# A change to a kernel

A Trainium2 kernel in Tile for eight cores. Each change is traced through the code before it is run; then its result is given, and at the end why.

## The inputs

From the reference program:

~~~python
D_MODEL = 1024
BATCH = 1
SEQ = 512
DEPTH = 1
D_MIX = D_MODEL
POOL_WIDTH = D_MIX // 4
POOL_WINDOWS = (2, 4, 8, 16)
POOL_GROUP = POOL_WIDTH // len(POOL_WINDOWS)
ATT_WIDTH = D_MIX - POOL_WIDTH
HEAD_DIM = 64
N_ATT_HEADS = ATT_WIDTH // HEAD_DIM
DILATED_GROUPS = ((128, 1), (512, 4), (2048, 16))
ATT_BLOCK = 128
N_BUCKETS = 32
MAX_DISTANCE = 2048
N_EXPERTS = 32
TOP_K = 4
D_FF = D_MODEL
SWIGLU_LIMIT = 7.0
SWIGLU_ALPHA = 1.702
MOE_BLOCK = 128
RMS_EPS = 1e-5
NEG_INF = -1e30
kernel_name = 'hybrid_pool_dilated_attn_moe'
_drawn_inputs = setup_float32
def setup_float32(seed: int = 0) -> dict:
    key = jax.random.key(0)
    ks = jax.random.split(key, 16)
    f32 = jnp.float32
    n_in = POOL_WIDTH + 3 * ATT_WIDTH
    nrm = lambda k, shape, scale: jax.random.normal(k, shape, f32) * scale
    return {
        'x': jax.random.normal(ks[0], (BATCH, SEQ, D_MODEL), f32),
        'norm1_g': 1.0 + nrm(ks[1], (DEPTH, D_MODEL), 0.05),
        'w_in': nrm(ks[2], (DEPTH, D_MODEL, n_in), D_MODEL ** -0.5),
        'pool_w': nrm(ks[3], (DEPTH, len(POOL_WINDOWS), POOL_GROUP, POOL_GROUP), POOL_GROUP ** -0.5),
        'pool_scale': 1.0 + nrm(ks[4], (DEPTH, POOL_WIDTH), 0.1),
        'rel_bias': nrm(ks[5], (N_BUCKETS, N_ATT_HEADS), 0.5),
        'w_out': nrm(ks[6], (DEPTH, D_MIX, D_MODEL), D_MIX ** -0.5),
        'norm2_g': 1.0 + nrm(ks[7], (DEPTH, D_MODEL), 0.05),
        'router_w': nrm(ks[8], (DEPTH, D_MODEL, N_EXPERTS), D_MODEL ** -0.5),
        'router_b': nrm(ks[9], (DEPTH, N_EXPERTS), 0.01),
        'w_gate_up': nrm(ks[10], (DEPTH, N_EXPERTS, D_MODEL, 2 * D_FF), D_MODEL ** -0.5),
        'b_gate_up': nrm(ks[11], (DEPTH, N_EXPERTS, 2 * D_FF), 0.02),
        'w_down': nrm(ks[12], (DEPTH, N_EXPERTS, D_FF, D_MODEL), D_FF ** -0.5),
        'b_down': nrm(ks[13], (DEPTH, N_EXPERTS, D_MODEL), 0.02),
        'final_g': 1.0 + nrm(ks[14], (D_MODEL,), 0.05),
    }
def setup_float32(seed=0):
    import zlib
    import numpy as np
    out = dict(_drawn_inputs(seed))
    spreads = {}
    factors = {'b_gate_up': 5.538, 'b_down': 6.299}
    for name, (base, spread) in spreads.items():
        noise = np.random.default_rng([zlib.crc32(name.encode()), seed]).standard_normal(out[name].shape)
        drawn = base * np.exp(spread * noise) if base else spread * noise
        out[name] = __import__('jax').numpy.asarray(drawn.astype(out[name].dtype))
    for name, factor in factors.items():
        out[name] = (out[name] * factor).astype(out[name].dtype)
    return out
def setup_inputs():
    return {k: jnp.asarray(v).astype(jnp.bfloat16) for k, v in setup_float32(0).items()}
~~~

## The kernel

This version passes the check below. Parts that the changes do not touch are left out, as marked.

~~~python
import math
from contextlib import ExitStack
import ml_dtypes
import numpy as np
import concourse.bass as bass
import concourse.tile as tile
from concourse import mybir
from concourse.kernels.custom_comms.operand import get_peer_info
from concourse.libnrt import ArmIdentity
BF = mybir.dt.bfloat16
F32 = mybir.dt.float32
HF = mybir.dt.float16
ALU = mybir.AluOpType
ACT = mybir.ActivationFunctionType
AX = mybir.AxisListType
G8 = [list(range(8))]
CORES = ("core_a", "core_b", "hbm")
CAP = 64
EPS = 1e-5
NEG = -30000.0
WBUFS = 13
DEPTH = 4
N0, N1 = 18, 22
BUCKET_STARTS = [*range(16), 16, 22, 30, 40, 54, 73, 99, 134, 182, 246, 332, 450]
def input_shard_spec():
    return {
        "w_gate_up": (None, CORES, None, None),
        "b_gate_up": (None, CORES, None),
        "w_down": (None, CORES, None, None),
    }
def _bf(a):
    return np.asarray(a, np.float32).astype(ml_dtypes.bfloat16)
# ... lines 33 to 41 left out
        mult = (delta <= 128) + (delta % 4 == 0) + (delta % 16 == 0)
# ... lines 43 to 64 left out
def _const_bf():
    eye = np.eye(128, dtype=np.float32)
    tri = np.zeros((128, 128), np.float32)
    one = np.zeros((128, 128), np.float32)
    for k in range(64):
        one[k, :] = 1.0
        for m in range(128):
            tri[k, m] = 1.0 if k < m % 64 else 0.0
    iota = np.broadcast_to(np.arange(1, CAP + 1, dtype=np.float32)[None], (128, CAP))
    return _bf(np.concatenate([eye, eye[::-1], tri, one, iota], axis=1))
def kernel(tc, ins, outs):
    with ExitStack() as es:
        _Kernel(tc, ins, outs, es).run()
class _Kernel:
    def __init__(self, tc, ins, outs, es):
        self.tc, self.nc, self.ins, self.out = tc, tc.nc, ins, outs[0]
        self.pool = es.enter_context(tc.sbuf_pool(name="main", bufs=1))
        self.wp = es.enter_context(tc.sbuf_pool(name="wts", bufs=1))
        self.psp = es.enter_context(tc.psum_pool(name="ps", bufs=1))
        self.drp = es.enter_context(tc.tile_pool(name="dr", bufs=1, space=bass.MemoryType.DRAM))
    def T(self, shape, dt, name, **kw):
        return self.pool.tile(shape, dt, name=name, **kw)
    def PS(self, dt=F32, last=False):
        return self.psp.tile([128, 512 if dt == F32 else 1024], dt, tag="pl" if last else "ps", bufs=1 if last else 7, name="ps")
    def run(self):
        with self.tc.manual_schedule(engines={mybir.EngineType.PE, mybir.EngineType.SP, mybir.EngineType.Pool}):
            self.body()
    def exchange(self, dst, src, **pattern):
        tc = self.tc
        with tc.collective(replica_groups=G8, shared_outs=[dst], sems=1) as cc:
            (s0,) = cc.sems
            inc = cc.remote_dma_broadcast_einops(dst, src, remote_sem=s0, **pattern)
            cc.wait_inc(s0, inc, acquire=[dst])
    def stream(self):
        ins = self.ins
        for i in range(16):
            e, j = divmod(i, 4)
            t = self.gu[e, j] = self.wp.tile([128, 8, 2, 256], BF, tag="w", bufs=WBUFS, name="gu")
# ... lines 103 to 106 left out
        for i in range(8):
            q, e2 = divmod(i, 2)
            t = self.wp.tile([128, 2, 8, 256], BF, tag="w", bufs=WBUFS, name="wd")
            for ee in range(2):
# ... lines 111 to 113 left out
                for fh in range(2):
                    yield self.wdma(t[:, ee, 4 * fh:4 * fh + 4, :], src[:, 4 * fh:4 * fh + 4, q * 256:(q + 1) * 256])
    def weights(self, upto, after=None):
        while len(self.wq) < upto and next(self.wgen, None) is not None:
            if after is not None:
                self.dep(self.wq[-1], after.ins, "turn")
                after = None
    def dep(self, later, earlier, reason):
        self.tc.add_manual_dep(later, earlier.name, mybir.DependencyInfo(mybir.DependencyClass.Sync, mybir.DependencyReason.DATA), reason=reason)
    def wdma(self, dst, src):
        d = self.nc.sync.dma_start(out=dst, in_=src)
        if len(self.wq) >= DEPTH:
            self.dep(d.ins, self.wq[-DEPTH], "pace")
        self.wq.append(d.ins)
        return d
    def body(self):
        tc, nc, ins, out = self.tc, self.nc, self.ins, self.out
        T, PS = self.T, self.PS
        PE, DVE, SC, POOL, SP = nc.tensor, nc.vector, nc.scalar, nc.gpsimd, nc.sync
        self.gu, self.wd, self.wq, self.wgen = {}, {}, [], self.stream()
        SLOW = dict(allow_slow_non_contiguous=True)
        cbf_d = nc.inline_tensor(_const_bf(), name="cbf")
        oh_d = nc.inline_tensor(_bias_rows(), name="onehot")
        band_d = nc.inline_tensor(_pool_bands(), name="bands")
        def ids(eng):
            pid = eng.partition_id()
            grp = eng.snap(pid // 2)
            odd = eng.snap(pid % 2)
            return pid, grp, odd, eng.snap(grp * 3 + odd * 2), eng.snap(grp * 3 + 1)
# ... lines 143 to 151 left out
        SC.dma_start(out=cbf[:], in_=cbf_d[:, :])
        rowsb = T([8, 128], BF, "rowsb")
        SC.dma_start(out=rowsb[0:8, :], in_=ins["norm1_g"][0].rearrange("(k p) -> k p", p=128))
# ... lines 155 to 157 left out
        ident, flip, tri, ones = (cbf[:, 128 * n:128 * n + 128] for n in range(4))
        iota = cbf[:, 512:512 + CAP]
# ... lines 160 to 162 left out
        for o, src, n in ((0, hA * 64 + 256, 64), (64, hB * 64 + 256, 64), (128, hA * 64 + 1024, 64), (192, hB * 64 + 1024, 64),
                          (256, hA * 64 + 1792, 64)):
            SP.dma_start(out=wraw[:, :, o:o + n], in_=win[:, :, bass.ds(src, n)])
        ppid, pgrp, podd, pA, pB = ids(POOL)
        POOL.dma_start(out=lw[0:32, 0:1], in_=ins["rel_bias"][:, bass.ds(pA, 1)], **SLOW)
        POOL.dma_start(out=lw[0:32, 1:2], in_=ins["rel_bias"][:, bass.ds(pB, 1)], **SLOW)
        oh = T([34, 640], BF, "oh")
        POOL.dma_start(out=oh[:], in_=oh_d[:, :])
# ... lines 171 to 174 left out
        pfill = PS(last=True)
        def fill(n, cols=512, bank=pfill):
            for _ in range(n):
                PE.matmul(bank[:, :cols], wz[:, 0:128], wz[:, :cols], start=True, stop=True)
# ... lines 179 to 186 left out
        bline = self.drp.tile([2, 640], HF, name="bline")
        line = T([2, 640], HF, "line")
# ... lines 189 to 206 left out
        SP.dma_start(out=bline[:], in_=line[:])
        for o, src, n in ((320, hB * 64 + odd * 32 + 1792, 32), (352, grp * 64, 64)):
# ... lines 209 to 211 left out
        SP.dma_start(out=tab[:], in_=bass.AP(tensor=bline[:].tensor, offset=0, ap=[[1, 128], [640, 2], [1, 512]]))
# ... lines 213 to 221 left out
        POOL.dma_start(out=band[:], in_=band_d[bass.ds(ppid, 1)].rearrange("a p b t -> p (a b) t"))
        plw = T([64, 32], BF, "plw")
        POOL.dma_start(out=plw[:], in_=ins["pool_w"][0][bass.ds(pgrp, 1), :, bass.ds(podd * 32, 32)].rearrange("a p d -> p (a d)"), **SLOW)
        pscb = T([128, 1], BF, "pscb")
        DVE.memset(pscb[:], 1.0)
        POOL.dma_start(out=pscb[96:128, :], in_=ins["pool_scale"][0, bass.ds(ppid * 32, 32)].rearrange("(p a) -> p a", a=1), **SLOW)
# ... lines 228 to 232 left out
        SP.dma_start(out=wos[0:64, :, 0, :], in_=wo2[0])
        SP.dma_start(out=wos[0:64, :, 1, :], in_=wo2[2])
        SP.dma_start(out=wos[64:96, :, 0, :], in_=wo2[1, 0:32])
        SP.dma_start(out=wos[64:96, :, 1, :], in_=wo2[1, 32:64])
        SP.dma_start(out=wo[96:128, :, :], in_=wod[0:256, :].rearrange("(r c) n -> c r n", c=32))
# ... lines 238 to 240 left out
        gfb = T([128, 512], BF, "gfb")
# ... lines 242 to 247 left out
        POOL.dma_start(out=rows2[64:72, :], in_=ins["norm2_g"][0].rearrange("(k p) -> k p", p=128))
        POOL.dma_start(out=rows2[0:64, :], in_=ins["b_gate_up"][0].rearrange("e (f p) -> (e f) p", p=128))
        POOL.dma_start(out=rw[:], in_=ins["router_w"][0].rearrange("(k p) e -> p k e", p=128))
        rb = T([128, 32], BF, "rb")
        POOL.dma_start(out=rb[:], in_=ins["router_b"][0].partition_broadcast(128))
        bdn = T([32, 1024], BF, "bdn")
        POOL.dma_start(out=bdn[:], in_=ins["b_down"][0])
# ... lines 255 to 258 left out
        every = T([128, 8, 512], BF, "every", tag="s2")
        gall = T([128, 8, 4], BF, "gall")
        rall = T([128, 8, 1], F32, "rall")
        block = ExitStack()
# ... lines 263 to 282 left out
        def scores(n):
# ... lines 284 to 295 left out
            DVE.reciprocal(rl[:], ll[:])
            DVE.tensor_scalar(pr[:, :w], pr[:, :w], rl[:], None, op0=ALU.mult)
            st[n] = pr
        def transposes(n):
            i, h = items[n]
            w = 128 * (i + 1)
            pr = st[n]
            pt = PS(HF)
            for j in range(i + 1):
                PE.transpose(pt[:, j * 128:(j + 1) * 128], pr[:, j * 128:(j + 1) * 128], identh[:])
            pts = T([128, 512], HF, "pts", bufs=3)
            (DVE.tensor_copy if h else SC.copy)(pts[:, :w], pt[:, :w])
            st[n] = pts
        def values(n):
            i, h = items[n]
            dv = slice(0, 64) if h == 0 else slice(64, 96)
            for j in range(i + 1):
                PE.matmul(mix[dv, i * 128:(i + 1) * 128], vu[:, j, dv], st[n][:, j * 128:(j + 1) * 128], start=j == 0, stop=j == i)
        mine = T([128, 8, 64], HF, "mine")
        mixv = mix[:].rearrange("p (s t) -> p s t", s=8)
        def evac(i):
            DVE.tensor_scalar(mine[:, 2 * i:2 * i + 2, :], mixv[:, 2 * i:2 * i + 2, :], psc[:], None, op0=ALU.mult)
        def vproj(ih):
            ps = PS()
            for ii in range(2):
                i = 2 * ih + ii
                for k in range(8):
                    PE.matmul(ps[:, ii * 160:ii * 160 + 160], hT[:, k, i * 128:(i + 1) * 128], wraw[:, k, 256:416], start=k == 0, stop=k == 7)
            DVE.tensor_tensor(vu[:, 2 * ih:2 * ih + 2, :], ps[:, 0:320].rearrange("p (a b) -> p a b", a=2),
                              rs[:, 2 * ih:2 * ih + 2].unsqueeze(2).to_broadcast([128, 2, 160]), op=ALU.mult)
        vproj(0)
        for n in range(2):
# ... lines 328 to 332 left out
        for i in range(4):
            PE.matmul(psb[0:64, i * 128:(i + 1) * 128], vu[:, i, 96:160], band[:, 0 if i == 0 else 1, :], start=True, stop=i == 0)
            if i:
                PE.matmul(psb[0:64, i * 128:(i + 1) * 128], vu[:, i - 1, 96:160], band[:, 2, :], start=False, stop=True)
        pooled = T([64, 512], HF, "pooled")
        SC.copy(pooled[:], psb[0:64, :])
        for n in range(8):
            transposes(n)
            fill(2, 256)
            if n + 4 < 8:
                scores(n + 4)
            if n == 1:
                PE.matmul(mix[96:128, :], plw[:], pooled[:], start=True, stop=True, tile_position=(0, 96))
            if n:
                values(n - 1)
# ... lines 348 to 350 left out
        evac(0)
        fill(4)
        send0 = cc.remote_dma_broadcast_einops(rec[:], mine[:], remote_sem=cc.sems[0], rearrange="R P S F -> S P R F")
        cc.wait_inc(cc.sems[0], send0, acquire=[rec[:]])
        self.weights(N1, cc.last_trigger)
        pair = T([128, 2, 64], F32, "pair")
        POOL.tensor_tensor(pair[:, 0, :], identf[:, 0:64], identf[:, 64:128], op=ALU.add)
        POOL.tensor_scalar(pair[:, 0, :], pair[:, 0, :], 1.0 / 1024.0, None, op0=ALU.mult)
        POOL.tensor_copy(pair[:, 1, :], pair[:, 0, :])
        pairv = pair[:].rearrange("p a b -> p (a b)")
        prow = PS(BF)
        PE.transpose(prow[:, 0:72], rows2[:], ident[0:72, 0:72])
        cols = T([128, 72], F32, "cols")
        SC.copy(cols[:], prow[:, 0:72])
        upb = T([128, 4, 8], F32, "upb")
        POOL.tensor_scalar(upb[:], cols[:, 0:64].rearrange("p (e g f) -> p e g f", g=2, f=8)[:, :, 1, :], 1.0, None, op0=ALU.add)
        rwg = T([128, 8, 32], F32, "rwg")
        POOL.tensor_tensor(rwg[:], rw[:], cols[:, 64:72].unsqueeze(2).to_broadcast([128, 8, 32]), op=ALU.mult)
        px = [PS(), PS()]
        for c in range(2):
            for r in range(8):
                for h in range(2):
                    PE.matmul(px[c][64 * h:64 * h + 64, 0:256], rec[:, r, :], wo[:, r, 512 * h + 256 * c:512 * h + 256 * c + 256], start=r == 0, stop=False)
            PE.matmul(px[c][:, 0:256], ident, xo[:, 256 * c:256 * c + 256], start=False, stop=True)
        x2 = T([128, 512], F32, "x2")
        junk2 = T([128, 512], BF, "junk2")
        def rstd_of(cols_, name):
            pp = PS()
            for n_, c_ in enumerate(cols_):
                PE.matmul(pp[:, 0:1], pairv, c_, start=n_ == 0, stop=n_ == len(cols_) - 1)
            s2 = T([128, 1], F32, name + "m")
            DVE.tensor_scalar(s2[:], pp[:, 0:1], EPS, None, op0=ALU.add)
            r_ = T([128, 1], F32, name + "r")
            POOL.tensor_tensor(r_[:], s2[:], mhalf[:], op=ALU.pow)
            return r_
        s1 = T([128, 2], F32, "n2s")
        SC.activation(junk2[:, 0:256], px[0][:, 0:256], ACT.Square, accum_out=s1[:, 0:1])
        DVE.tensor_copy(x2[:, 0:256], px[0][:, 0:256])
        SC.activation(junk2[:, 256:512], px[1][:, 0:256], ACT.Square, accum_out=s1[:, 1:2])
        DVE.tensor_copy(x2[:, 256:512], px[1][:, 0:256])
        pxt = PS()
        for c in range(2):
            PE.transpose(pxt[:, c * 128:(c + 1) * 128], x2[:, c * 128:(c + 1) * 128], identf[:])
        rstd2 = rstd_of([s1[:, 0:1], s1[:, 1:2]], "n2")
        h2 = T([128, 512], BF, "h2")
        DVE.scalar_tensor_tensor(h2[:], x2[:], rstd2[:], g2b[:], op0=ALU.mult, op1=ALU.mult)
        send1 = cc.remote_dma_broadcast_einops(every[:], h2[:], remote_sem=cc.sems[1], repeat="R p f -> S p R f")
        for c in range(2, 4):
            PE.transpose(pxt[:, c * 128:(c + 1) * 128], x2[:, c * 128:(c + 1) * 128], identf[:])
        x2t = T([128, 512], F32, "x2t", tag="hn", bufs=2)
        SC.copy(x2t[:], pxt[:])
        plg = PS()
        for kk in range(8):
            h, c = kk // 4, kk % 4
            for dup in range(2):
                PE.matmul(plg[64 * dup:64 * dup + 64, 0:32], x2t[:, c * 128 + 64 * h:c * 128 + 64 * h + 64], rwg[:, kk, :], start=kk == 0, stop=kk == 7)
        lg = T([128, 32], F32, "lg")
        DVE.scalar_tensor_tensor(lg[:], plg[:, 0:32], rstd2[:], rb[:], op0=ALU.mult, op1=ALU.add)
        v8 = T([128, 8], F32, "v8")
        DVE.max(v8[:], lg[:])
        nv = T([128, 1], F32, "nv")
        DVE.tensor_scalar(nv[:], v8[:, 0:1], -1.0, None, op0=ALU.mult)
        ex = T([128, 32], F32, "ex")
        SC.activation(ex[:], lg[:], ACT.Exp, bias=nv[:])
        em = T([128, 32], F32, "em")
        es_ = T([128, 1], F32, "es_")
        DVE.scalar_tensor_tensor(em[:], lg[:], v8[:, 3:4], ex[:], op0=ALU.is_ge, op1=ALU.mult, accum_out=es_[:])
        er = T([128, 1], F32, "er")
        DVE.reciprocal(er[:], es_[:])
        gates = T([128, 8, 4], BF, "gates")
        DVE.tensor_scalar(gates[:], em[:].rearrange("p (s e) -> p s e", s=8), er[:], None, op0=ALU.mult)
        send2 = cc.remote_dma_broadcast_einops(gall[:], gates[:], remote_sem=cc.sems[2], rearrange="R P S F -> S P R F")
        cc.wait_inc(cc.sems[1], send1, acquire=[every[:]])
        cc.wait_inc(cc.sems[2], send2, acquire=[gall[:]])
        gates_sent = cc.last_trigger
        x2b = T([128, 512], F32, "x2b", tag="junk", bufs=2)
        fill(5)
        pgt = PS(BF)
        PE.transpose(pgt[0:32, 0:128], gates[:].rearrange("p s e -> p (s e)"), ident)
        gtt = T([32, 128], BF, "gtt")
        SC.copy(gtt[:], pgt[0:32, 0:128])
        pbd = PS()
        for h in range(2):
            PE.matmul(pbd[64 * h:64 * h + 64, :], gtt[:, 0:64], bdn[:, 512 * h:512 * h + 512], start=True, stop=True)
        DVE.tensor_tensor(x2b[:], pbd[:], x2[:], op=ALU.add)
        fill(3)
        msk = T([128, 8, 4], BF, "msk")
        DVE.tensor_scalar(msk[:], gall[:], 0.0, None, op0=ALU.is_gt)
        ppos = PS()
        PE.matmul(ppos[:, 0:32], tri[0:64, :], msk[0:64].rearrange("p r e -> p (r e)"), start=True, stop=False)
        for r in range(7):
            PE.matmul(ppos[:, 4 * (r + 1):32], ones[0:64, :], msk[0:64, r:r + 1, :].to_broadcast([64, 7 - r, 4]), start=False, stop=r == 6)
        fill(3)
        posm = T([128, 8, 4], BF, "posm")
        self.weights(4 * WBUFS, gates_sent)
        DVE.scalar_tensor_tensor(posm[:].rearrange("p r e -> p (r e)"), ppos[:, 0:32], 1.0, msk[:].rearrange("p r e -> p (r e)"), op0=ALU.add, op1=ALU.mult)
        def onehot(pos):
            P = T([128, 8, 4, CAP], BF, "P", tag="s4")
            for r, n in ((0, 1), (1, 1), (2, 2), (4, 2), (6, 2)):
                DVE.tensor_tensor(P[:, r:r + n].rearrange("p r e s -> p (r e) s"), iota.unsqueeze(1).to_broadcast([128, 4 * n, CAP]),
                                  pos[:, r:r + n, :].rearrange("p r e -> p (r e)").unsqueeze(2).to_broadcast([128, 4 * n, CAP]), op=ALU.is_equal)
            return P
        def gather(P, eighth):
            XT = T([128, 8, 4 * CAP], BF, "XT", tag="s1")
            for cc2 in range(2):
                pg = {(c, h): PS(last=eighth and cc2 == 1 and c + h == 4) for c in (2 * cc2, 2 * cc2 + 1) for h in range(2)}
                for r in range(8):
                    for c in (2 * cc2, 2 * cc2 + 1):
                        for h in range(2):
                            hs = slice(64 * h, 64 * h + 64)
                            PE.matmul(pg[c, h][:, 0:4 * CAP], every[hs, r, c * 128:(c + 1) * 128], P[hs, r].rearrange("p e s -> p (e s)"), start=r == 0, stop=r == 7)
                for lo, hi in ((0, CAP), (CAP, 4 * CAP)) if cc2 else ((0, 4 * CAP),):
                    for c, h in pg:
                        (SC.copy if h else DVE.tensor_copy)(XT[:, 4 * h + c, lo:hi], pg[c, h][:, lo:hi])
            return XT
        P = onehot(posm)
        XT = gather(P, True)
        posr = T([128, 8, 4], F32, "posr")
        DVE.scalar_tensor_tensor(posr[:].rearrange("p r e -> p (r e)"), ppos[:, 0:32], 1.0, msk[:].rearrange("p r e -> p (r e)"), op0=ALU.add, op1=ALU.mult)
        rounds = T([128, 1], F32, "rounds")
        top = T([128, 1], F32, "top")
        roundi = T([128, 1], mybir.dt.int32, "roundi")
        def count_rounds():
            pc = PS()
            PE.matmul(pc[:, 0:32], ones[0:64, :], msk[0:64].rearrange("p r e -> p (r e)"), start=True, stop=True)
            cnt = T([128, 4], F32, "cnt")
            DVE.tensor_reduce(cnt[:], pc[:, 0:32].rearrange("p (r e) -> p e r", r=8), AX.X, ALU.add)
            DVE.tensor_reduce(top[:], cnt[:], AX.X, ALU.max)
            DVE.tensor_scalar(rounds[:], top[:], float(CAP), None, op0=ALU.is_gt)
            for n in range(2, -(-512 // CAP)):
                DVE.scalar_tensor_tensor(rounds[:], top[:], float(n * CAP), rounds[:], op0=ALU.is_gt, op1=ALU.add)
            send3 = cc.remote_dma_broadcast_einops(rall[:], rounds[:], remote_sem=cc.sems[3], repeat="R p f -> S p R f")
            cc.wait_inc(cc.sems[3], send3, acquire=[rall[:]])
            block.close()
            DVE.tensor_reduce(top[:], rall[:].rearrange("p r f -> p (r f)"), AX.X, ALU.max)
            DVE.tensor_copy(roundi[:], top[:])
        def onehots(ee, P, psl, eighth):
            if ee == 0:
                psl.extend((PS(last=eighth), PS()))
            pts = [PS(BF), PS(BF)]
            for r in range(8):
                hs = slice(64 * (r % 2), 64 * (r % 2) + 64)
                PE.transpose(pts[r % 2][0:CAP, (r // 2) * 64:(r // 2) * 64 + 64], P[hs, r, ee, :], ident[hs, hs])
            for r in range(8):
                hs = slice(64 * (r % 2), 64 * (r % 2) + 64)
                PE.matmul(psl[r % 2][0:CAP, ee:ee + 1], P[hs, r, ee, :], gall[hs, r, ee:ee + 1], start=r < 2, stop=r >= 6)
            gv = gat[0:CAP, ee, :].rearrange("p (a b t) -> p b a t", b=2, t=64)
            for b in range(2):
                (SC.copy if b else DVE.tensor_copy)(gv[:, b], pts[b][0:CAP, 0:256].rearrange("p (a t) -> p a t", a=4))
            if ee == 3:
                DVE.tensor_copy(gsl[0:CAP, :], psl[0][0:CAP, 0:4])
                DVE.tensor_tensor(gsl[0:CAP, :], gsl[0:CAP, :], psl[1][0:CAP, 0:4], op=ALU.add)
        gat = T([128, 4, 512], BF, "gat", tag="s5")
        gsl = T([128, 4], F32, "gsl")
        def gateup(e, XT, slot, after):
            gs = T([128, 8, CAP], BF, "gs", bufs=2)
            us = T([128, 8, CAP], BF, "us", bufs=2)
            for j in range(4):
                fs = slice(2 * j, 2 * j + 2)
                wt = slot(j)
                for g in range(2):
                    pgu = PS()
                    for ff in range(2):
                        for k in range(8):
                            PE.matmul(pgu[:, ff * CAP:(ff + 1) * CAP], wt[:, k, g, ff * 128:(ff + 1) * 128],
                                      XT[:, k, e * CAP:(e + 1) * CAP], start=k == 0, stop=k == 7)
                    pv = pgu[:, 0:2 * CAP].rearrange("p (f s) -> p f s", f=2)
                    if g == 0:
                        DVE.tensor_tensor(gs[:, fs, :], pv, cols[:, e * 16 + 2 * j:e * 16 + 2 * j + 2].unsqueeze(2).to_broadcast([128, 2, CAP]), op=ALU.add)
                    else:
                        for ff in range(2):
                            SC.activation(us[:, 2 * j + ff, :], pv[:, ff, :], ACT.Identity, bias=upb[:, e, 2 * j + ff:2 * j + ff + 1])
                after(j)
            DVE.tensor_scalar(gs[:], gs[:], 7.0, None, op0=ALU.min)
            sg = T([128, 8, CAP], BF, "sg", tag="sgd")
            SC.activation(sg[:], gs[:], ACT.Sigmoid, scale=1.702)
            DVE.tensor_tensor(sg[:], sg[:], gs[:], op=ALU.mult)
            DVE.tensor_scalar(us[:], us[:], 8.0, -6.0, op0=ALU.min, op1=ALU.max)
            a = T([128, 8, CAP], BF, f"act{e}")
            DVE.tensor_tensor(a[:], us[:], sg[:], op=ALU.mult)
            return a
        act = []
        psl = []
        def after(e, j):
            if e == 1:
                onehots(j, P, psl, True)
            if e == 2 and j == 0:
                count_rounds()
            self.weights(4 * WBUFS + 16 * e + 4 * (j + 1))
        for e in range(4):
            act.append(gateup(e, XT, lambda j: self.gu[e, j], lambda j: after(e, j)))
        self.weights(96)
        x3 = T([128, 512], F32, "x3", tag="hn", bufs=2)
        s3 = T([128, 2], F32, "n3s")
        xg = T([128, 512], F32, "xg", tag="hn", bufs=2)
        px3 = None
        rs = T([128, 8, 8, 2, 64], BF, "rs", tag="s3")
        snd = [rs[:, q] for q in range(4)]
        rcv = [rs[:, 4 + q] for q in range(4)]
        sums = {}
        def presum(q):
            sums[q] = T([128, 2, 64], BF, "sm", bufs=2)
            half = T([128, 4, 128], F32, "half", tag="junk", bufs=2)
            rv = rcv[q].rearrange("p r k t -> p r (k t)")
            POOL.tensor_tensor(half[:], rv[:, 0:4, :], rv[:, 4:8, :], op=ALU.add)
            POOL.tensor_tensor(half[:, 0:2, :], half[:, 0:2, :], half[:, 2:4, :], op=ALU.add)
            POOL.tensor_tensor(sums[q][:].rearrange("p k t -> p (k t)"), half[:, 0, :], half[:, 1, :], op=ALU.add)
        def reduce(q):
            h, a = divmod(q, 2)
            hs = slice(64 * h, 64 * h + 64)
            cs = slice(256 * a, 256 * a + 256)
            if q < 3:
                sm = sums[q]
                for kk in range(2):
                    PE.matmul(px3[hs, 256 * a + 128 * kk:256 * a + 128 * kk + 128], sm[:, kk, :], ident, start=True, stop=True)
            else:
                for kk in range(2):
                    for r in range(8):
                        PE.matmul(px3[hs, 256 * a + 128 * kk:256 * a + 128 * kk + 128], rcv[q][:, r, kk, :], ident, start=r == 0, stop=r == 7)
            DVE.tensor_tensor(x3[hs, cs], px3[hs, cs], x2b[hs, cs], op=ALU.add)
            POOL.tensor_tensor(xg[hs, cs], x3[hs, cs], gfb[hs, cs], op=ALU.mult)
            SC.activation(junk2[hs, cs], x3[hs, cs], ACT.Square, accum_out=s3[hs, a:a + 1])
        def down(e, a, wt):
            py = PS()
            for f in range(8):
                PE.matmul(py[0:CAP, 0:256], a[:, f, :], wt[:, f, :], start=f == 0, stop=f == 7)
            yg = T([128, 256], BF, "yg", bufs=3)
            if e % 2:
                DVE.tensor_scalar(yg[0:CAP, :], py[0:CAP, 0:256], gsl[0:CAP, e:e + 1], None, op0=ALU.mult)
            else:
                SC.activation(yg[0:CAP, :], py[0:CAP, 0:256], ACT.Copy, scale=gsl[0:CAP, e:e + 1])
            return yg
        def combine(e, yg, po):
            for kk in range(2):
                PE.matmul(po[kk][:], yg[0:CAP, kk * 128:(kk + 1) * 128], gat[0:CAP, e, :], start=e == 0, stop=e == 3)
        def tokens(bank):
            return bank[:].rearrange("p (s t) -> p s t", s=8)
        def finish(q, e, yg, po):
            combine(e, yg, po)
            if e == 3:
                DVE.tensor_copy(snd[q][:, :, 0, :], tokens(po[0]))
                SC.copy(snd[q][:, :, 1, :], tokens(po[1]))
                self.exchange(rcv[q], snd[q], rearrange="R P S a b -> S P R a b")
        pend = None
        for q in range(4):
            po = [PS(), PS()]
            for e in range(4):
                yg = down(e, act[e], self.wd[q, e])
                if pend:
                    finish(*pend)
                pend = (q, e, yg, po)
                if q and e == 3:
                    presum(q - 1)
                if q == 2 and e == 1:
                    px3 = PS(last=True)
                if q >= 2 and e == 1:
                    reduce(q - 2)
        finish(*pend)
        spare = PS()
        fill(2, bank=spare)
        reduce(2)
        fill(4, bank=spare)
        self.overflow(roundi, posr, onehot, gather, onehots, gateup, down, combine, tokens, snd, rcv, ident, x2b, x3, xg, gfb, s3, junk2)
        reduce(3)
        rstd3 = rstd_of([s3[:, 0:1], s3[:, 1:2]], "n3")
        y = T([128, 512], BF, "y")
        DVE.tensor_scalar(y[:, 0:256], xg[:, 0:256], rstd3[:], None, op0=ALU.mult)
        SC.activation(y[:, 256:512], xg[:, 256:512], ACT.Copy, scale=rstd3[:])
        fin = T([128, 8, 512], BF, "fin", tag="s2")
        oview = out[0].rearrange("(r t) (h c) -> h t r c", r=8, h=2)
        pa_of = {a.logical: a.pa for a in (ArmIdentity(k, n=128) for k in range(128))}
        with tc.collective(replica_groups=G8, shared_outs=[fin[:]], sems=3) as cc:
            for arm in tc.SwitchCoreId([mybir.EngineType.Pool, mybir.EngineType.SP, mybir.EngineType.Activation], n=128):
                rank = arm.logical % 8
                base = arm.logical - rank
                if rank:
                    peer = get_peer_info(arm.pa, pa_of[base])
                    cc.remote_dma(fin[:, rank, :], y[:], remote_sem=cc.sems[(rank - 1) // 3], pid=peer.peer_pid, routing_id=peer.peer_routing_id, dma_engine_mask=peer.peer_dma_mask)
                else:
                    cc.wait_entry_barrier(synchronizes=[fin[:]])
                    for h in range(2):
                        hs = slice(64 * h, 64 * h + 64)
                        (SP if h else SC).dma_start(out=oview[h, :, 0:1], in_=y[hs, :].unsqueeze(1))
                    for n in range(3):
                        ranks = range(3 * n + 1, min(3 * n + 4, 8))
                        total = sum(bin(get_peer_info(pa_of[base + r], arm.pa).peer_dma_mask).count("1") for r in ranks)
                        sl = slice(ranks[0], ranks[-1] + 1)
                        cc.wait_inc(cc.sems[n], total, acquire=[fin[:, sl, :]])
                        for h in range(2):
                            hs = slice(64 * h, 64 * h + 64)
                            (SP if h else SC).dma_start(out=oview[h, :, sl], in_=fin[hs, sl, :])
    def overflow(self, roundi, posr, onehot, gather, onehots, gateup, down, combine, tokens, snd, rcv, ident, x2b, x3, xg, gfb, s3, junk2):
        tc, nc, ins, PS = self.tc, self.nc, self.ins, self.PS
        PE, DVE, SC, POOL, SP = nc.tensor, nc.vector, nc.scalar, nc.gpsimd, nc.sync
        n = nc.values_load(roundi[0:1, 0:1], min_val=0, max_val=-(-512 // CAP) - 1, skip_runtime_bounds_check_because="a count of thresholds passed")
        with tc.If(n > 0):
            for q in range(4):
                POOL.memset(snd[q], 0.0)
            with tc.For_i(0, n):
                DVE.tensor_scalar(posr[:], posr[:], -float(CAP), None, op0=ALU.add)
                P = onehot(posr)
                XT = gather(P, False)
                acts, psl = [], []
                for e in range(4):
                    src = ins["w_gate_up"][0, e].rearrange("(k p) c -> p k c", p=128)
                    def slot(j):
                        t = self.wp.tile([128, 8, 2, 256], BF, tag="w", bufs=WBUFS, name="gu")
                        for g in range(2):
                            SP.dma_start(out=t[:, :, g, :], in_=src[:, :, g * 1024 + 256 * j:g * 1024 + 256 * j + 256])
                        return t
                    acts.append(gateup(e, XT, slot, lambda j: None))
                    onehots(e, P, psl, False)
                for q in range(4):
                    po = [PS(), PS()]
                    for e in range(4):
                        t = self.wp.tile([128, 2, 8, 256], BF, tag="w", bufs=WBUFS, name="wd")
                        SP.dma_start(out=t[:, 0], in_=ins["w_down"][0, e].rearrange("(f p) c -> p f c", p=128)[:, :, q * 256:(q + 1) * 256])
                        combine(e, down(e, acts[e], t[:, 0]), po)
                    for kk in range(2):
                        DVE.tensor_tensor(snd[q][:, :, kk, :], snd[q][:, :, kk, :], tokens(po[kk]), op=ALU.add)
            for q in range(4):
                h, a = divmod(q, 2)
                hs, cs = slice(64 * h, 64 * h + 64), slice(256 * a, 256 * a + 256)
                self.exchange(rcv[0], snd[q], rearrange="R P S a b -> S P R a b")
                px = PS()
                for kk in range(2):
                    for r in range(8):
                        PE.matmul(px[hs, 128 * kk:128 * kk + 128], rcv[0][:, r, kk, :], ident, start=r == 0, stop=r == 7)
                to = x3 if q < 3 else x2b
                DVE.tensor_tensor(to[hs, cs], to[hs, cs], px[hs, 0:256], op=ALU.add)
                if q < 3:
                    POOL.tensor_tensor(xg[hs, cs], x3[hs, cs], gfb[hs, cs], op=ALU.mult)
                    SC.activation(junk2[hs, cs], x3[hs, cs], ACT.Square, accum_out=s3[hs, a:a + 1])
~~~

## The check

Each version is built for the chip and then run in the instruction-level simulator with its race detector on. The run must end, and the outputs must be finite and agree with the reference within bounds. A version can fail by a data race, a semaphore race, a deadlock, NaN or inf, wrong values, a read of memory that it has not written, or a refusal by the build. The simulator fills memory that was never written with NaN and refuses most reads of bytes that still belong to an earlier tile. Tile gives a tile its slot at its first write; tiles of one tag take their slots in the order in which the code first writes them, while other ready work may be reordered; a deadlock over slots is found when the kernel is built.

## Change 1, to the kernel above

~~~diff
--- before.py
+++ after.py
@@ -450,10 +450,10 @@
                 DVE.tensor_tensor(P[:, r:r + n].rearrange("p r e s -> p (r e) s"), iota.unsqueeze(1).to_broadcast([128, 4 * n, CAP]),
                                   pos[:, r:r + n, :].rearrange("p r e -> p (r e)").unsqueeze(2).to_broadcast([128, 4 * n, CAP]), op=ALU.is_equal)
             return P
-        def gather(P, eighth):
+        def gather(P):
             XT = T([128, 8, 4 * CAP], BF, "XT", tag="s1")
             for cc2 in range(2):
-                pg = {(c, h): PS(last=eighth and cc2 == 1 and c + h == 4) for c in (2 * cc2, 2 * cc2 + 1) for h in range(2)}
+                pg = {(c, h): PS(last=cc2 == 1 and c + h == 4) for c in (2 * cc2, 2 * cc2 + 1) for h in range(2)}
                 for r in range(8):
                     for c in (2 * cc2, 2 * cc2 + 1):
                         for h in range(2):
@@ -464,7 +464,7 @@
                         (SC.copy if h else DVE.tensor_copy)(XT[:, 4 * h + c, lo:hi], pg[c, h][:, lo:hi])
             return XT
         P = onehot(posm)
-        XT = gather(P, True)
+        XT = gather(P)
         posr = T([128, 8, 4], F32, "posr")
         DVE.scalar_tensor_tensor(posr[:].rearrange("p r e -> p (r e)"), ppos[:, 0:32], 1.0, msk[:].rearrange("p r e -> p (r e)"), op0=ALU.add, op1=ALU.mult)
         rounds = T([128, 1], F32, "rounds")
@@ -484,25 +484,29 @@
             block.close()
             DVE.tensor_reduce(top[:], rall[:].rearrange("p r f -> p (r f)"), AX.X, ALU.max)
             DVE.tensor_copy(roundi[:], top[:])
-        def onehots(ee, P, psl, eighth):
-            if ee == 0:
-                psl.extend((PS(last=eighth), PS()))
+        def transposed(pv, gv, to, psl, col):
             pts = [PS(BF), PS(BF)]
             for r in range(8):
                 hs = slice(64 * (r % 2), 64 * (r % 2) + 64)
-                PE.transpose(pts[r % 2][0:CAP, (r // 2) * 64:(r // 2) * 64 + 64], P[hs, r, ee, :], ident[hs, hs])
+                PE.transpose(pts[r % 2][0:CAP, (r // 2) * 64:(r // 2) * 64 + 64], pv(hs, r), ident[hs, hs])
             for r in range(8):
                 hs = slice(64 * (r % 2), 64 * (r % 2) + 64)
-                PE.matmul(psl[r % 2][0:CAP, ee:ee + 1], P[hs, r, ee, :], gall[hs, r, ee:ee + 1], start=r < 2, stop=r >= 6)
-            gv = gat[0:CAP, ee, :].rearrange("p (a b t) -> p b a t", b=2, t=64)
+                PE.matmul(psl[r % 2][0:CAP, col:col + 1], pv(hs, r), gv(hs, r), start=r < 2, stop=r >= 6)
+            tv = to.rearrange("p (a b t) -> p b a t", b=2, t=64)
             for b in range(2):
-                (SC.copy if b else DVE.tensor_copy)(gv[:, b], pts[b][0:CAP, 0:256].rearrange("p (a t) -> p a t", a=4))
+                (SC.copy if b else DVE.tensor_copy)(tv[:, b], pts[b][0:CAP, 0:256].rearrange("p (a t) -> p a t", a=4))
+        def slot_gates(to, psl, n):
+            DVE.tensor_copy(to, psl[0][0:CAP, 0:n])
+            DVE.tensor_tensor(to, to, psl[1][0:CAP, 0:n], op=ALU.add)
+        def onehots(ee):
+            if ee == 0:
+                psl.extend((PS(last=True), PS()))
+            transposed(lambda hs, r: P[hs, r, ee, :], lambda hs, r: gall[hs, r, ee:ee + 1], gat[0:CAP, ee, :], psl, ee)
             if ee == 3:
-                DVE.tensor_copy(gsl[0:CAP, :], psl[0][0:CAP, 0:4])
-                DVE.tensor_tensor(gsl[0:CAP, :], gsl[0:CAP, :], psl[1][0:CAP, 0:4], op=ALU.add)
+                slot_gates(gsl[0:CAP, :], psl, 4)
         gat = T([128, 4, 512], BF, "gat", tag="s5")
         gsl = T([128, 4], F32, "gsl")
-        def gateup(e, XT, slot, after):
+        def gateup(xt, gbias, ubias, name, slot, after):
             gs = T([128, 8, CAP], BF, "gs", bufs=2)
             us = T([128, 8, CAP], BF, "us", bufs=2)
             for j in range(4):
@@ -513,32 +517,32 @@
                     for ff in range(2):
                         for k in range(8):
                             PE.matmul(pgu[:, ff * CAP:(ff + 1) * CAP], wt[:, k, g, ff * 128:(ff + 1) * 128],
-                                      XT[:, k, e * CAP:(e + 1) * CAP], start=k == 0, stop=k == 7)
+                                      xt(k), start=k == 0, stop=k == 7)
                     pv = pgu[:, 0:2 * CAP].rearrange("p (f s) -> p f s", f=2)
                     if g == 0:
-                        DVE.tensor_tensor(gs[:, fs, :], pv, cols[:, e * 16 + 2 * j:e * 16 + 2 * j + 2].unsqueeze(2).to_broadcast([128, 2, CAP]), op=ALU.add)
+                        DVE.tensor_tensor(gs[:, fs, :], pv, gbias[:, 2 * j:2 * j + 2].unsqueeze(2).to_broadcast([128, 2, CAP]), op=ALU.add)
                     else:
                         for ff in range(2):
-                            SC.activation(us[:, 2 * j + ff, :], pv[:, ff, :], ACT.Identity, bias=upb[:, e, 2 * j + ff:2 * j + ff + 1])
+                            SC.activation(us[:, 2 * j + ff, :], pv[:, ff, :], ACT.Identity, bias=ubias[:, 2 * j + ff:2 * j + ff + 1])
                 after(j)
             DVE.tensor_scalar(gs[:], gs[:], 7.0, None, op0=ALU.min)
             sg = T([128, 8, CAP], BF, "sg", tag="sgd")
             SC.activation(sg[:], gs[:], ACT.Sigmoid, scale=1.702)
             DVE.tensor_tensor(sg[:], sg[:], gs[:], op=ALU.mult)
             DVE.tensor_scalar(us[:], us[:], 8.0, -6.0, op0=ALU.min, op1=ALU.max)
-            a = T([128, 8, CAP], BF, f"act{e}")
+            a = T([128, 8, CAP], BF, name)
             DVE.tensor_tensor(a[:], us[:], sg[:], op=ALU.mult)
             return a
         act = []
         psl = []
         def after(e, j):
             if e == 1:
-                onehots(j, P, psl, True)
+                onehots(j)
             if e == 2 and j == 0:
                 count_rounds()
             self.weights(4 * WBUFS + 16 * e + 4 * (j + 1))
         for e in range(4):
-            act.append(gateup(e, XT, lambda j: self.gu[e, j], lambda j: after(e, j)))
+            act.append(gateup(lambda k: XT[:, k, e * CAP:(e + 1) * CAP], cols[:, e * 16:e * 16 + 8], upb[:, e, :], f"act{e}", lambda j: self.gu[e, j], lambda j: after(e, j)))
         self.weights(96)
         x3 = T([128, 512], F32, "x3", tag="hn", bufs=2)
         s3 = T([128, 2], F32, "n3s")
@@ -548,10 +552,10 @@
         snd = [rs[:, q] for q in range(4)]
         rcv = [rs[:, 4 + q] for q in range(4)]
         sums = {}
-        def presum(q):
+        def presum(q, src):
             sums[q] = T([128, 2, 64], BF, "sm", bufs=2)
             half = T([128, 4, 128], F32, "half", tag="junk", bufs=2)
-            rv = rcv[q].rearrange("p r k t -> p r (k t)")
+            rv = src.rearrange("p r k t -> p r (k t)")
             POOL.tensor_tensor(half[:], rv[:, 0:4, :], rv[:, 4:8, :], op=ALU.add)
             POOL.tensor_tensor(half[:, 0:2, :], half[:, 0:2, :], half[:, 2:4, :], op=ALU.add)
             POOL.tensor_tensor(sums[q][:].rearrange("p k t -> p (k t)"), half[:, 0, :], half[:, 1, :], op=ALU.add)
@@ -570,15 +574,15 @@
             DVE.tensor_tensor(x3[hs, cs], px3[hs, cs], x2b[hs, cs], op=ALU.add)
             POOL.tensor_tensor(xg[hs, cs], x3[hs, cs], gfb[hs, cs], op=ALU.mult)
             SC.activation(junk2[hs, cs], x3[hs, cs], ACT.Square, accum_out=s3[hs, a:a + 1])
-        def down(e, a, wt):
+        def down(a, wt, gate, on_dve):
             py = PS()
             for f in range(8):
                 PE.matmul(py[0:CAP, 0:256], a[:, f, :], wt[:, f, :], start=f == 0, stop=f == 7)
             yg = T([128, 256], BF, "yg", bufs=3)
-            if e % 2:
-                DVE.tensor_scalar(yg[0:CAP, :], py[0:CAP, 0:256], gsl[0:CAP, e:e + 1], None, op0=ALU.mult)
+            if on_dve:
+                DVE.tensor_scalar(yg[0:CAP, :], py[0:CAP, 0:256], gate, None, op0=ALU.mult)
             else:
-                SC.activation(yg[0:CAP, :], py[0:CAP, 0:256], ACT.Copy, scale=gsl[0:CAP, e:e + 1])
+                SC.activation(yg[0:CAP, :], py[0:CAP, 0:256], ACT.Copy, scale=gate)
             return yg
         def combine(e, yg, po):
             for kk in range(2):
@@ -595,12 +599,12 @@
         for q in range(4):
             po = [PS(), PS()]
             for e in range(4):
-                yg = down(e, act[e], self.wd[q, e])
+                yg = down(act[e], self.wd[q, e], gsl[0:CAP, e:e + 1], e % 2)
                 if pend:
                     finish(*pend)
                 pend = (q, e, yg, po)
                 if q and e == 3:
-                    presum(q - 1)
+                    presum(q - 1, rcv[q - 1])
                 if q == 2 and e == 1:
                     px3 = PS(last=True)
                 if q >= 2 and e == 1:
@@ -609,8 +613,66 @@
         spare = PS()
         fill(2, bank=spare)
         reduce(2)
-        fill(4, bank=spare)
-        self.overflow(roundi, posr, onehot, gather, onehots, gateup, down, combine, tokens, snd, rcv, ident, x2b, x3, xg, gfb, s3, junk2)
+        n = nc.values_load(roundi[0:1, 0:1], min_val=0, max_val=-(-512 // CAP) - 1, skip_runtime_bounds_check_because="a count of thresholds passed")
+        with tc.If(n > 0):
+            for q in range(4):
+                POOL.memset(snd[q], 0.0)
+            with tc.For_i(0, n):
+                DVE.tensor_scalar(posr[:], posr[:], -float(CAP), None, op0=ALU.add)
+                with tc.For_i(0, 4) as e:
+                    pe = T([128, 8], F32, "pe")
+                    DVE.tensor_copy(pe[:].unsqueeze(2), posr[:, :, bass.ds(e, 1)])
+                    ge = T([128, 8], BF, "ge")
+                    DVE.tensor_copy(ge[:].unsqueeze(2), gall[:, :, bass.ds(e, 1)])
+                    gb = T([128, 8], F32, "gb")
+                    DVE.tensor_copy(gb[:], cols[:, bass.ds(e * 16, 8)])
+                    ub = T([128, 8], F32, "ub")
+                    DVE.tensor_copy(ub[:].unsqueeze(1), upb[:, bass.ds(e, 1), :])
+                    Pe = T([128, 8, CAP], BF, "Pe", tag="s4")
+                    DVE.tensor_tensor(Pe[:], iota.unsqueeze(1).to_broadcast([128, 8, CAP]), pe[:].unsqueeze(2).to_broadcast([128, 8, CAP]), op=ALU.is_equal)
+                    Xe = T([128, 8, CAP], BF, "Xe", tag="s1")
+                    for c in range(4):
+                        pg = [PS(), PS()]
+                        for r in range(8):
+                            for h in range(2):
+                                hs = slice(64 * h, 64 * h + 64)
+                                PE.matmul(pg[h][:, 0:CAP], every[hs, r, c * 128:(c + 1) * 128], Pe[hs, r, :], start=r == 0, stop=r == 7)
+                        for h in range(2):
+                            (SC.copy if h else DVE.tensor_copy)(Xe[:, 4 * h + c, :], pg[h][:, 0:CAP])
+                    pslx = [PS(), PS()]
+                    gate = T([128, 512], BF, "gatx")
+                    gslx = T([128, 1], F32, "gslx")
+                    transposed(lambda hs, r: Pe[hs, r, :], lambda hs, r: ge[hs, r:r + 1], gate[0:CAP, :], pslx, 0)
+                    slot_gates(gslx[0:CAP, :], pslx, 1)
+                    src = ins["w_gate_up"][0, bass.ds(e, 1)].rearrange("a (k p) c -> p (a k) c", p=128)
+                    def slot(j):
+                        t = self.wp.tile([128, 8, 2, 256], BF, tag="w", bufs=WBUFS, name="gu")
+                        for g in range(2):
+                            SP.dma_start(out=t[:, :, g, :], in_=src[:, :, g * 1024 + 256 * j:g * 1024 + 256 * j + 256])
+                        return t
+                    ax = gateup(lambda k: Xe[:, k, :], gb, ub, "actx", slot, lambda j: None)
+                    for q in range(4):
+                        po = [PS(), PS()]
+                        t = self.wp.tile([128, 2, 8, 256], BF, tag="w", bufs=WBUFS, name="wd")
+                        SP.dma_start(out=t[:, 0], in_=ins["w_down"][0, bass.ds(e, 1)].rearrange("a (f p) c -> p (a f) c", p=128)[:, :, q * 256:(q + 1) * 256])
+                        yg = down(ax, t[:, 0], gslx[0:CAP, :], True)
+                        for kk in range(2):
+                            PE.matmul(po[kk][:], yg[0:CAP, kk * 128:(kk + 1) * 128], gate[0:CAP, :], start=True, stop=True)
+                            DVE.tensor_tensor(snd[q][:, :, kk, :], snd[q][:, :, kk, :], tokens(po[kk]), op=ALU.add)
+            for q in range(4):
+                h, a = divmod(q, 2)
+                hs, cs = slice(64 * h, 64 * h + 64), slice(256 * a, 256 * a + 256)
+                self.exchange(rcv[0], snd[q], rearrange="R P S a b -> S P R a b")
+                presum(q, rcv[0])
+                px = PS()
+                for kk in range(2):
+                    PE.matmul(px[hs, 128 * kk:128 * kk + 128], sums[q][:, kk, :], ident, start=True, stop=True)
+                to = x3 if q < 3 else x2b
+                DVE.tensor_tensor(to[hs, cs], to[hs, cs], px[hs, 0:256], op=ALU.add)
+                if q < 3:
+                    POOL.tensor_tensor(xg[hs, cs], x3[hs, cs], gfb[hs, cs], op=ALU.mult)
+                    SC.activation(junk2[hs, cs], x3[hs, cs], ACT.Square, accum_out=s3[hs, a:a + 1])
+        fill(3, bank=spare)
         reduce(3)
         rstd3 = rstd_of([s3[:, 0:1], s3[:, 1:2]], "n3")
         y = T([128, 512], BF, "y")
@@ -639,45 +701,3 @@
                         for h in range(2):
                             hs = slice(64 * h, 64 * h + 64)
                             (SP if h else SC).dma_start(out=oview[h, :, sl], in_=fin[hs, sl, :])
-    def overflow(self, roundi, posr, onehot, gather, onehots, gateup, down, combine, tokens, snd, rcv, ident, x2b, x3, xg, gfb, s3, junk2):
-        tc, nc, ins, PS = self.tc, self.nc, self.ins, self.PS
-        PE, DVE, SC, POOL, SP = nc.tensor, nc.vector, nc.scalar, nc.gpsimd, nc.sync
-        n = nc.values_load(roundi[0:1, 0:1], min_val=0, max_val=-(-512 // CAP) - 1, skip_runtime_bounds_check_because="a count of thresholds passed")
-        with tc.If(n > 0):
-            for q in range(4):
-                POOL.memset(snd[q], 0.0)
-            with tc.For_i(0, n):
-                DVE.tensor_scalar(posr[:], posr[:], -float(CAP), None, op0=ALU.add)
-                P = onehot(posr)
-                XT = gather(P, False)
-                acts, psl = [], []
-                for e in range(4):
-                    src = ins["w_gate_up"][0, e].rearrange("(k p) c -> p k c", p=128)
-                    def slot(j):
-                        t = self.wp.tile([128, 8, 2, 256], BF, tag="w", bufs=WBUFS, name="gu")
-                        for g in range(2):
-                            SP.dma_start(out=t[:, :, g, :], in_=src[:, :, g * 1024 + 256 * j:g * 1024 + 256 * j + 256])
-                        return t
-                    acts.append(gateup(e, XT, slot, lambda j: None))
-                    onehots(e, P, psl, False)
-                for q in range(4):
-                    po = [PS(), PS()]
-                    for e in range(4):
-                        t = self.wp.tile([128, 2, 8, 256], BF, tag="w", bufs=WBUFS, name="wd")
-                        SP.dma_start(out=t[:, 0], in_=ins["w_down"][0, e].rearrange("(f p) c -> p f c", p=128)[:, :, q * 256:(q + 1) * 256])
-                        combine(e, down(e, acts[e], t[:, 0]), po)
-                    for kk in range(2):
-                        DVE.tensor_tensor(snd[q][:, :, kk, :], snd[q][:, :, kk, :], tokens(po[kk]), op=ALU.add)
-            for q in range(4):
-                h, a = divmod(q, 2)
-                hs, cs = slice(64 * h, 64 * h + 64), slice(256 * a, 256 * a + 256)
-                self.exchange(rcv[0], snd[q], rearrange="R P S a b -> S P R a b")
-                px = PS()
-                for kk in range(2):
-                    for r in range(8):
-                        PE.matmul(px[hs, 128 * kk:128 * kk + 128], rcv[0][:, r, kk, :], ident, start=r == 0, stop=r == 7)
-                to = x3 if q < 3 else x2b
-                DVE.tensor_tensor(to[hs, cs], to[hs, cs], px[hs, 0:256], op=ALU.add)
-                if q < 3:
-                    POOL.tensor_tensor(xg[hs, cs], x3[hs, cs], gfb[hs, cs], op=ALU.mult)
-                    SC.activation(junk2[hs, cs], x3[hs, cs], ACT.Square, accum_out=s3[hs, a:a + 1])
~~~

### Trace

1. The hunks, in the order of the diff.
 - `gather(P)`: the `eighth` flag goes, and `last=` now depends on `cc2 == 1 and c + h == 4` alone; PSUM tags "ps" (7 banks) and "pl" (1 bank).
 - `onehots` splits into `transposed(pv, gv, to, psl, col)` and `slot_gates(to, psl, n)`; banks `pts`, `psl`; tiles `gat`, `gsl`.
 - `gateup(xt, gbias, ubias, name, slot, after)`: operands arrive as views; tiles `gs`, `us`, `sg`, `act{e}`.
 - `presum(q, src)` and `down(a, wt, gate, on_dve)`: the operand is passed in; tags "sm", "junk", "yg".
 - The overflow method is written inside `body`, with `tc.For_i(0, 4) as e` nested in `tc.For_i(0, n)`; new tiles `pe`, `ge`, `gb`, `ub`, `Pe` (s4), `Xe` (s1), `gatx`, `gslx`, `actx`.
 - The overflow reduction calls `presum(q, rcv[0])` and does one matmul per kk. `fill(4, bank=spare)` before the branch becomes `fill(3, bank=spare)` after it.

2. `gather`. Only `XT = gather(P)` still calls it, and the old call passed True, so the bank choice there is the same. At cc2=1 the pairs are (2,0), (2,1), (3,0), (3,1), and c+h==4 picks (3,1) alone for "pl". Could the overflow still ask for "pl" while `px3` owns it? The overflow no longer calls `gather` or `onehots`; its `pg` and `pslx` are plain `PS()`. No new use of "pl" appears.

3. `transposed` and `onehots` on the main path. For ee=0: `psl.extend((PS(last=True), PS()))`, then r=0 transposes P[0:64,0,0,:] into pts[0] columns 0:64, r=1 puts P[64:128,1,0,:] into pts[1] columns 0:64, and r=7 goes to pts[1] columns 192:256. `to` is `gat[0:CAP, ee, :]`, [64,512], and its view gives a=4, b=2, t=64, so block r lands at a=r//2, b=r%2. `gv` now names the gate callable; does a store still use it as a view? The copies write `tv[:, b]`, so no. `psl`, `P` and `gat` are closure names bound before the first call in `after(1, 0)`. At ee=3 `slot_gates` sums four columns as before.

4. `gateup` on the main path. For e=2, j=3 the old gate bias was cols 38:40; now gbias = cols 32:40, and [:,6:8] is 38:40. The up bias upb[:,2,6:7] equals ubias[:,6:7]. Each lambda reads `e` late, but `gateup` calls them inside the same trip of the Python loop. Later `with tc.For_i(0, 4) as e` rebinds `e`, after all those calls. The rebinding of `n`, `src`, `px`, `gate` and `slot` in `body` also needs a look: `scores`, `transposes`, `values` and `fill` take n as a parameter, and the output code rebinds n itself. The main `down` gets `gsl[0:CAP, e:e + 1]` with `e % 2`, the old choice of engine.

5. Is the overflow path taken, and the same way on each core? 512 tokens with 4 choices over 32 experts average 64 per expert, which equals CAP, so some expert passes 64 and n is at least 1. `rall` gathers every core's `rounds` and takes the maximum, so all cores take one n and all four exchanges. `max_val` is 7 as before.

6. Round arithmetic. `posr` is reduced by 64 once, outside the inner loop, so e=0..3 all see the same round. In round 1 a token of position 65 gives 1 and 128 gives 64; unselected tokens give -64 and positions 1..64 give at most 0, so none of them match `iota` 1..64. For n=2 the next round covers 129..192. The subtraction writes `posr` before the inner reads on the same engine; Tile tracks it as a RAW on one tile.

7. Dynamic slices. `posr[:, :, bass.ds(e, 1)]` is [128,8,1] and matches `pe[:].unsqueeze(2)`; `gall` likewise into bf16 `ge`. `cols[:, bass.ds(e * 16, 8)]` covers 0:8 at e=0, 16:24 at e=1 and 48:56 at e=3, inside 72. `upb[:, bass.ds(e, 1), :]` is [128,1,8]. The offsets step whole elements along the free dimension; partition dim 0 is untouched, which the Trainium skill's SBUF page requires. Writers: `cols` by `SC.copy`, `upb` by `POOL.tensor_scalar`, `gall` by the acquired exchange, all long before. The weight views put a one-element `a` dimension next to k or f, giving [128,8,2048] and [128,8,1024], and e at most 3 stays in the four experts held per core.

8. Gather in the loop. At c=0, r=0: every[0:64,0,0:128] times Pe[0:64,0,:] into pg[0], and the upper half into pg[1]. Both operands sit on the same partitions, and the two row tiles use separate banks, as the Trainium skill's PSUM page demands. Copies go to Xe index 4h+c: 0 and 4 for c=0, 3 and 7 for c=3. All eight rows of Xe are written before `xt(k)` reads k=0..7. `Pe` (1,024 bytes) and `Xe` (1,024 bytes) fit the s4 and s1 slots, whose old tiles P and XT had their last reads at e=1 and e=3 of the main pass.

9. Gates and combine. `gate[0:CAP, :]` is fully written by the two `tv` copies: four 64-column blocks each, 512 columns. Rows 64:128 are never written; does anything read them? The matmul takes gate[0:CAP, :] only. `gslx[0:CAP, :]` is written by `slot_gates` and read as a [64,1] scalar on the same partitions as `py[0:CAP]`. The product is [128,512] per kk with `start=True, stop=True`, then added to `snd[q]`. Summing per expert rather than in PSUM adds a few bf16 roundings of a small correction; no term is lost or repeated, because the memset precedes both loops.

10. PSUM slots. `spare` is first written by `fill(2, bank=spare)` and now lives across the branch, leaving 6 "ps" banks. Peak need: `pslx` 2 plus `pts` 2, and leftover `pg` 2, whose copies depend on finished matmuls only; later py 1 and po 2. Does a held bank stall rotation? `psl[1]` on the main path stays live across eight pgu and eight pts tiles, more than 7 allocations, so slots come from whichever are free. Each wait is on a copy or add whose inputs PE has already issued. No cycle. The final fill writes only `spare`, which nobody reads.

11. Weight slots: 4 gu plus 4 wd per inner trip against 13, each read by matmuls later in the same trip; only t[:, 0] of wd is written and only it is read. `actx`, `gatx` and `pe` have one buffer, so the next trip's writes wait on this trip's readers or the loop barrier.

12. Reduction. `presum(0, rcv[0])` writes `half` in tag "junk", bufs=2. `x2b` holds one of them until `reduce(3)`; does the second come free? Each `half` dies at its third Pool add, so yes. "sm" has two slots: `sums[1]` and `sums[2]` were read in `reduce(1)` and `reduce(2)`, both before the branch. For q=0..3 a matmul reads each `sums[q]` soon after. `reduce(3)` uses `rcv[3]`, untouched by the overflow. The next exchange into `rcv[0]` declares it as a shared output, so the Pool reads are tracked there. Sum over r of eight blocks, [128,64] transposed by `ident`, gives px[hs, 128 columns]: same layout as before. Pool touches SBUF only.

13. Space: new tiles are 1,024 (`gatx`) + 1,024 (`actx`) + a few padded small ones, about 2.2 KiB. The full total depends on tiles in left-out lines and cannot be formed.

14. Weighing. No certain fault was found. The riskiest new access is the register-offset read `posr[:, :, bass.ds(e, 1)]` and its kin in the nested loop, closed by `with tc.For_i(0, 4) as e`, which bounds e at 3. Remaining doubt is the unseen space total and the held `spare` bank. The forecast is a pass.

Verdict before the run: it passes the check (chance of passing: 77 in 100).

### Result

The version deadlocked.

~~~text
concourse.bass_interp.DeadlockException: Deadlock detected!
Tile ps_1946 (needed by I-1905, BassTileConditionalBlock from kernel.py::617) is waiting for a slot of tag 'ps' (without tag= or offset=, a tile's tag is its name) of pool 'ps' (bufs=7); only 1 of that tag's slots is held (by ps_1890), but this control-flow block can't start until as many are free as its body uses.
If the tiles on a line above must be live at the same time, raise bufs= for their tag or give some of them another tag.
Core 0, ins I-2355, InstMatmult from kernel.py::178 deadlocked waiting for instruction I-1905, BassTileConditionalBlock from kernel.py::617 to start in instruction I-2355
Core 0, ins I-2356, InstMatmult from kernel.py::178 deadlocked waiting for instruction I-2355, InstMatmult from kernel.py::178 to start in instruction I-2356
Core 0, ins I-2357, InstMatmult from kernel.py::178 deadlocked waiting for instruction I-2356, InstMatmult from kernel.py::178 to start in instruction I-2357
Core 0, ins I-2358, InstMatmult from kernel.py::573 deadlocked waiting for instruction I-2357, InstMatmult from kernel.py::178 to start in instruction I-2358
Core 0, ins I-2359, InstMatmult from kernel.py::573 deadlocked waiting for instruction I-2358, InstMatmult from kernel.py::573 to start in instruction I-2359
Core 0, ins I-2360, InstMatmult from kernel.py::573 deadlocked waiting for instruction I-2359, InstMatmult from kernel.py::573 to start in instruction I-2360
Core 0, ins I-2364, InstMatmult from kernel.py::573 deadlocked waiting for instruction I-2363, InstMatmult from /op
~~~

## Trying a fix

The message says that the conditional block I-1905, the new `with tc.If(n > 0)`, cannot start: its body uses all 7 "ps" slots and ps_1890 holds one. That tile is `spare`. `fill(2, bank=spare)` writes it before the branch, and the change moved its last use to `fill(3, bank=spare)` after the branch. Those three matmuls are I-2355 to I-2357. The block waits for the bank's release, the release for the fills, and the fills for the block. The matmuls of `reduce(3)`, from I-2358 on, queue behind; the message is cut after them. Step 10 counted 6 free banks and let the body rotate over them, but a block reserves its banks before it starts. A repair must end `spare` before the branch. A fresh bank for the last fill does so and keeps that fill after the branch. `px3` also spans the branch, but in "pl", which the body does not use.

~~~diff
--- before.py
+++ after.py
@@ -673,5 +673,5 @@
                     POOL.tensor_tensor(xg[hs, cs], x3[hs, cs], gfb[hs, cs], op=ALU.mult)
                     SC.activation(junk2[hs, cs], x3[hs, cs], ACT.Square, accum_out=s3[hs, a:a + 1])
-        fill(3, bank=spare)
+        fill(3, bank=PS())
         reduce(3)
         rstd3 = rstd_of([s3[:, 0:1], s3[:, 1:2]], "n3")
~~~

The last use of `spare` is now `fill(2, bank=spare)`, so all 7 "ps" banks can be free at the branch; the new bank is first written after it. No space is added. The remaining risk is the same rule at another tag: `half` takes "junk" inside the block while `x2b` holds one of its two slots. One slot should be enough. A pass is more likely than not. Chance of passing: 70 in 100.

The patched version passed the check.

The run confirms that ending `spare` before the branch lets the block start, and that "junk" holds no second deadlock; the patched version was not run on a chip. The patch cures the fault for the check and keeps the fill after the branch, giving up only the reuse of one bank. "A repair must end `spare` before the branch" is too strict: a body that needed 6 banks would also do.

## Why change 1 failed

The rule that decides the case comes from the message: a control-flow block "can't start until as many are free as its body uses". A tile of the same tag that is live across the block and not used in it is therefore not available to it, however fast the body would release its own banks. In the passing kernel both fills of `spare` stood before the call to `self.overflow(...)`, so the bank was free by then.

On a chip. The build stops while the instructions are being ordered, so no program exists and nothing reaches a chip.

The trace in hindsight. Step 10 went wrong. It saw that `spare` "now lives across the branch", then tested whether slots could rotate tile by tile inside the body and concluded "No cycle." It took for granted that the block could start with 6 banks free and wait inside.

The printed code showed the rest. `bufs=1 if last else 7` gives the limit, the body takes `pg`, `pslx`, `pts`, `pgu`, `py`, `po` and `px` from that tag, and `fill(3, bank=spare)` after the block is `spare`'s last writer.

Step 10 also miscounted: `psl[1]` is first written after j=0 of e=1, so six `pgu` tiles follow it in its lifetime, and six `pts` tiles, since the first two `pts` are written before it; neither count is eight.

Step 14 ranked the register-offset reads as the riskiest and left the held bank as residual doubt. The patched version keeps those reads and passes.

To carry over. When a tile is live across a control-flow block such as a `tc.If` that does not use it, check that the slots of its tag left free cover the block's whole demand at its start, since the block waits for them before any of its body runs. Moving a use from before the block to after it is one way to make a tile live across it.
